# A change to a kernel

A Trainium2 kernel in raw Bass. Each change is traced through the code before it is run; then its result is given, and at the end why.

## The inputs

From the reference program:

~~~python
D_MODEL = 1024
BATCH = 1
SEQ = 512
DEPTH = 2
DEC_BATCH = 8
DEC_SEQ = 1
PAST_LEN = 512
PAGE_SIZE = 128
N_A_LAYERS = DEPTH // 2
N_B_LAYERS = DEPTH - N_A_LAYERS
SSM_EXPAND = 2
SSM_WIDTH = SSM_EXPAND * D_MODEL
SSM_GROUP = 16
SSM_GROUPS = SSM_WIDTH // SSM_GROUP
SSM_STATE = 64
SSM_CHUNK = 128
DT_MIN = 0.001
DT_MAX = 0.1
HEAD_DIM = 64
N_HEADS = D_MODEL // HEAD_DIM
ATTN_WIDTH = N_HEADS * HEAD_DIM
DILATION_GROUPS = ((128, 1), (512, 4), (2048, 16))
N_GROUPS = len(DILATION_GROUPS)
MAX_WINDOW = max(w for w, _ in DILATION_GROUPS)
ALIBI_MAX_EXP = 8.0
RMS_EPS = 1e-6
NEG_INF = -1e30
kernel_name = 'yoco_s5_dilated_alibi_step'
~~~

The reference program's inputs, by name, type and shape:

~~~text
x_prompt: float32 [1, 512, 1024]
x_sample: float32 [8, 1, 1024]
state_s5_re: float32 [1, 8, 128, 64]
state_s5_im: float32 [1, 8, 128, 64]
cache_kv: float32 [8, 512, 2, 16, 64]
a_norm_pre: float32 [1, 1024]
a_w_in: float32 [1, 1024, 4096]
a_lam_re: float32 [1, 128, 64]
a_lam_im: float32 [1, 128, 64]
a_log_dt: float32 [1, 128]
a_b_re: float32 [1, 128, 64, 16]
a_b_im: float32 [1, 128, 64, 16]
a_c_re: float32 [1, 128, 16, 64]
a_c_im: float32 [1, 128, 16, 64]
a_d: float32 [1, 2048]
a_w_glu: float32 [1, 2048, 4096]
a_b_glu: float32 [1, 4096]
a_w_out: float32 [1, 2048, 1024]
a_norm_post: float32 [1, 1024]
kv_norm: float32 [1024]
w_kv: float32 [1024, 2048]
b_norm_pre: float32 [1, 1024]
b_w_in: float32 [1, 1024, 4096]
b_w_out: float32 [1, 1024, 1024]
b_norm_post: float32 [1, 1024]
~~~

## The kernel

This version passes the check below. Parts that the changes do not touch are left out, as marked.

~~~python
import math
from contextlib import ExitStack
import concourse.bass as bass
from concourse import mybir
F32 = mybir.dt.float32
F32R = mybir.dt.float32r
ALU = mybir.AluOpType
ACT = mybir.ActivationFunctionType
AX_X = mybir.AxisListType.X
P = 128
D = 1024
DT = D // P
W2 = 2048
WT = W2 // P
SEQ = 512
# ... lines 16 to 21 stand in the diff
ST = 64
L = 8
NC = SEQ // L
EPS = 1e-6
C_FIRST = NC + 1
C_LAST = C_FIRST + NS
YC = C_LAST
UC = NS + YC
XC = NS + NC
V_APRE, V_APOST, V_KV, V_BPRE, V_BPOST, V_D, V_BGLU = 0, 8, 16, 24, 32, 40, 56
NVEC = 88
N_HEADS = 16
HD = 64
# ... lines 35 to 40 left out
    def at(self, name, shape, offset, dtype=F32):
# ... lines 42 to 47 left out
class Dense:
    def __init__(self, nc, mem, name, units, first):
        def sem(x):
            return nc.alloc_semaphore(f"{name}_{x}")
        self.nc = nc
        self.mem = mem
# ... lines 54 to 75 left out
    def load_first(self, sp, before=None, total=0):
# ... lines 77 to 83 left out
    def split_hi_first(self, act, before=None, total=0):
# ... lines 85 to 102 left out
    def products(self, a, s, xh, xl, k0, first, last, wait_block=None):
        nc, mem = self.nc, self.mem
        for k in range(8):
# ... lines 106 to 108 left out
            for i, (w, x) in enumerate(terms):
                for lo, hi in CUTS:
                    ins = nc.tensor.matmul(
                        mem.acc[a][:, 256 + lo:256 + hi], w[s][:, k, :], x[:, k0 + k, lo:hi],
                        start=first and k == 0 and i == 0, stop=last and k == 7 and i == 2)
        ins.then_inc(self.unit_read, 1)
    def first_tiles(self, pe, xh, xl, wait_block):
        nc, mem = self.nc, self.mem
# ... lines 117 to 119 left out
        for k in range(8):
            wait_block(k)
            for a in range(2):
                for i, (w, x) in enumerate(((mem.wh, xh), (mem.wh, xl), (mem.wl, xh))):
                    for lo, hi in CUTS:
                        ins = nc.tensor.matmul(mem.acc[a][:, 256 + lo:256 + hi], w[a][:, k, :], x[:, k, lo:hi],
                                               start=k == 0 and i == 0, stop=k == 7 and i == 2)
                if k == 7:
                    ins.then_inc(self.unit_read, 1)
    def early_tile(self, pe, xh, xl, wait_block):
        for u in range(2):
            pe.wait_ge(self.lo_ready, u + 3)
            self.products(0, u, xh, xl, 8 * u, u == 0, u == 1, wait_block)
    def tile(self, pe, t, a, turn, xh, xl):
        pe.wait_ge(self.acc_free[a], turn + 1)
# ... lines 135 to 140 stand in the diff
    return w.rearrange("(k p) m -> p k m", p=P)
def cols(i, n=P):
    return bass.ds(i * n, n)
def paired(eng, start, end, body):
    if start % 2:
        body(start, 1, start // 2)
        start += 1
    if end - start >= 4:
        with eng.Fori(start // 2, end // 2) as h:
            body(2 * h, 0, h)
            body(2 * h + 1, 1, h)
    else:
# ... lines 153 to 156 left out
def plan(nc):
    mem = Memory(nc)
    o = 0
    mem.ident, o = mem.at("ident", [P, P], o)
    mem.ones, o = mem.at("ones", [P, P], o)
    mem.vec, o = mem.at("vec", [P, NVEC], o)
    mem.cst, o = mem.at("cst", [P, 8], o)
    o = 2048
    mem.xT, o = mem.at("xT", [P, DT, TOK], o)
    mem.acth_at = o
    mem.acth, o = mem.at("act_hi", [P, WT, TOK], o, F32R)
    mem.actl_at = o
    mem.actl, o = mem.at("act_lo", [P, WT, TOK], o, F32R)
    mem.ring_at = o
    mem.raw, mem.wh, mem.wl = [], [], []
# ... lines 172 to 179 left out
    mem.rest = o
    return mem
class Norm:
    def __init__(self, nc, mem, name, at):
        def sem(x):
            return nc.alloc_semaphore(f"{name}_{x}")
        self.nc, self.mem, self.name = nc, mem, name
        self.sq = []
        self.tmp = []
        for s in range(2):
            t, at = mem.at(f"{name}_sq{s}", [P, TOK], at)
            self.sq.append(t)
        for s in range(2):
            t, at = mem.at(f"{name}_tmp{s}", [P, TOK], at)
            self.tmp.append(t)
        self.root, at = mem.at(f"{name}_root", [P, TOK], at)
        self.rstd, at = mem.at(f"{name}_rstd", [P, TOK], at)
        self.end = at
# ... lines 198 to 203 stand in the diff
        act.wait_ge(self.summed, f + 1)
        act.activation(self.sq[q][:, :], x, ACT.Square).then_inc(self.squared, 1)
    def add(self, pe, f, q, first=False, last=False):
        pe.wait_ge(self.squared, f + 1)
        for h, (lo, hi) in enumerate(CUTS):
            ins = self.nc.tensor.matmul(self.mem.aux[h][:, 0:hi - lo], self.mem.ones[:, :],
                                        self.sq[q][:, lo:hi], start=first, stop=last)
        ins.then_inc(self.summed, 1)
    def fold(self, v, f):
        total = self.tmp[0][:, :]
        v.wait_ge(self.squared, f + 1)
        if f == 1:
            v.tensor_tensor(total, self.sq[0][:, :], self.sq[1][:, :], ALU.add).then_inc(self.summed, 2)
        elif f > 1:
            v.wait_ge(self.summed, f + 2)
# ... lines 219 to 230 stand in the diff
        ins.then_inc(self.rooted, 1)
    def invert(self, v):
        v.wait_ge(self.rooted, 1)
        v.reciprocal(self.rstd[:, :], self.root[:, :]).then_inc(self.rstd_ready, 1)
        v.wait_ge(self.rstd_ready, 1)
    def apply(self, v, gains, first, n0=0):
        mem = self.mem
        def low(f):
            v.wait_ge(self.act_hi, n0 + f + 1)
            v.tensor_tensor(mem.actl[:, first + f, :], self.tmp[f % 2][:, :],
                            mem.acth[:, first + f, :].bitcast(F32), ALU.subtract).then_inc(self.act_lo, 1)
        for f in range(DT):
            if f >= 2:
                v.wait_ge(self.act_lo, n0 + f - 1)
            v.scalar_tensor_tensor(self.tmp[f % 2][:, :], mem.xT[:, f, :], mem.vec[:, gains + f:gains + f + 1],
                                   self.rstd[:, :], ALU.mult, ALU.mult).then_inc(self.scaled, 1)
# ... lines 247 to 250 left out
    def apply_tile(self, v, gains, first, f, n0):
        mem = self.mem
        v.scalar_tensor_tensor(self.tmp[f % 2][:, :], mem.xT[:, f, :], mem.vec[:, gains + f:gains + f + 1],
                               self.rstd[:, :], ALU.mult, ALU.mult).then_inc(self.scaled, 1)
        v.wait_ge(self.act_hi, n0 + f + 1)
        v.tensor_tensor(mem.actl[:, first + f, :], self.tmp[f % 2][:, :],
                        mem.acth[:, first + f, :].bitcast(F32), ALU.subtract).then_inc(self.act_lo, 1)
        v.wait_ge(self.act_lo, n0 + f + 1)
    def apply_tile_hi(self, act, first, f, n0):
        act.wait_ge(self.scaled, n0 + f + 1)
        act.activation(self.mem.acth[:, first + f, :], self.tmp[f % 2][:, :], ACT.Copy).then_inc(self.act_hi, 1)
    def apply_hi(self, act, first, n0=0):
        for f in range(DT):
            act.wait_ge(self.scaled, n0 + f + 1)
            act.activation(self.mem.acth[:, first + f, :], self.tmp[f % 2][:, :], ACT.Copy).then_inc(self.act_hi, 1)
NB = 8
BG = G // NB
BP = BG // 2
def couple(mem, v, a8, b, src, dst, terms, total, chain, n):
    x, y = (mem.XH[:, :, cols(b, BP), i:i + NC - 1:2] for i in (src, dst))
    for z in range(2):
        a = a8[:, z, :, cols(b, BP)].unsqueeze(3).broadcast_to([P, 2, BP, NC // 2])
        ins = v.tensor_tensor(terms[:, z, :, :, :], x, a, ALU.mult)
# ... lines 274 to 279 left out
def intake(nc, mem, ten, dram):
    R = mem.rest
    mem.XH, o = mem.at("XH", [P, 2, NP, YC], R)
    xh_end = o
    mem.Ct, o = mem.at("Ct", [P, 2, NP, CH], o)
    mem.apow, o = mem.at("apow", [P, L + 1, 2, NP], o)
    mem.kts, o = mem.at("kernel_rows", [P, WT, 2 * P - CH], o)
    mem.p3_at = mem.scan_at = o
    mem.Bt, o = mem.at("Bt", [P, 2, NP, CH], o)
    mem.cb, o = mem.at("cb", [P, L, 2, NP], o)
    U = []
    mem.ux_at = o
# ... lines 292 to 300 left out
    mem.a8, o = mem.at("a8_matrix", [P, 2, 2, NP], o)
    xtok, _ = mem.at("xtok", [P, SEQ // P, D], 2048)
# ... lines 303 to 311 left out
    xsam, a = mem.at("xsam", [NS, D], a)
    xsq, _ = mem.at("x_squares", [P, D], mem.acth_at)
# ... lines 314 to 322 left out
    mem.Xs, a = mem.at("Xs", [P, 2, NP, NS], 2048)
    mem.C_early, a = mem.at("c_tab_early", [P, BP, 2, P], a)
    mem.so, a = mem.at("state_out", [P, 2, NS, NP], a)
    mem.srow = [mem.at(f"state_rows{z}", [NP, NS + 1, P], (8192, 2048)[z])[0] for z in range(2)]
# ... lines 327 to 340 left out
    acc, aux = mem.acc, mem.aux
# ... lines 342 to 345 left out
    mem.z_proj = nxt = Dense(nc, mem, "z_proj", 1, [w[:, :, W2 + P * n:W2 + P * n + P] for n in range(2)])
    with ExitStack() as ctx:
        def sem(x):
            return nc.alloc_semaphore(f"intake_{x}")
        v_in, c_in, h_in, l_in, b_in = (sem(x) for x in ("vec_in", "c_in", "h0_in", "lam_in", "b_in"))
        x_in = [sem(f"x_in{t}") for t in range(5)]
        masks, rows, dve = sem("masks"), sem("rows"), sem("dve_chain")
        dt_ready, l_full, v_full, v_moved = sem("dt_ready"), sem("lam_transposed"), sem("vec_transposed"), sem("vec_moved")
        a_in, a_out = sem("act_ask"), sem("act_done")
        summed, rooted, scale = sem("x_summed"), sem("x_rooted"), sem("x_scale_ready")
# ... lines 356 to 360 left out
        mem.chunks_stored = chunks_stored = [sem("chunks_stored0"), sem("chunks_stored1")]
# ... lines 362 to 369 left out
        def _(sp):
            for ri, name in enumerate(("a_lam_re", "a_lam_im")):
# ... lines 372 to 378 left out
            for rows_of, names, landed in ((brow, ("a_b_re", "a_b_im"), b_in), (crow, ("a_c_re", "a_c_im"), c_in)):
                for ri, name in enumerate(names):
# ... lines 381 to 404 left out
            for ri, name in enumerate(("state_s5_re", "state_s5_im")):
# ... lines 406 to 419 left out
        def _(pool):
            pool.memset(mem.ident[:, :], 0.0).then_inc(masks, 1)
            pool.memset(mem.ones[:, :], 1.0)
            pool.memset(ssum[:, :], 1.0)
            pool.memset(mem.cst[:, :], EPS).then_inc(masks, 1)
            pool.wait_ge(masks, 2)
            pool.affine_select(out=mem.ident[:, :], in_=mem.ident[:, :], compare_op=ALU.not_equal, fill=1.0,
# ... lines 427 to 435 left out
        def _(act):
# ... lines 437 to 451 left out
            act.activation(xsq[0:NS, :], xsam[:, :], ACT.Square, accum_out=ssum[0:NS, 4:5]).then_inc(summed, 1)
            act.wait_ge(summed, 1)
            act.activation(sroot[:, :], ssum[:, :], ACT.Sqrt, scale=1.0 / D, bias=mem.cst[:, 0:1]).then_inc(summed, 1)
            for t in range(4):
                act.wait_ge(x_in[t], 32)
                act.wait_ge(summed, t + 2)
                act.activation(xsq[:, :], xtok[:, t, :], ACT.Square, accum_out=ssum[:, t:t + 1]).then_inc(summed, 1)
            act.wait_ge(summed, 6)
            act.activation(sroot[:, :], ssum[:, :], ACT.Sqrt, scale=1.0 / D, bias=mem.cst[:, 0:1]).then_inc(rooted, 1)
            def high(f):
                act.wait_ge(x_full_n, f + 1)
                act.activation(mem.acth[:, f, 0:SEQ], aux[f % 3][:, :], ACT.Copy,
                               scale=mem.vec[:, V_APRE + f:V_APRE + f + 1]).then_inc(act_hi, 1)
# ... lines 465 to 480 left out
            def copy_x(b, r):
                act.wait_ge(x_full, 4 * (b + 2) + r + 1)
                x = aux[2 + r % 2][:, 0:4 * XC].rearrange("p (c z n) -> p c z n", c=2, z=2)
                pair = bass.ds(b * BP + 2 * r, 2)
                act.activation(mem.XH[:, :, pair, 1:NC + 1].rearrange("p z c n -> p c z n"), x[:, :, :, NS:XC], ACT.Copy)
                act.activation(mem.Xs[:, :, pair, :].rearrange("p z c n -> p c z n"), x[:, :, :, 0:NS],
# ... lines 487 to 516 left out
        def _(v):
# ... lines 518 to 523 left out
            dtb = dtr[:, :].unsqueeze(2).broadcast_to([NP, 2, ST])
# ... lines 525 to 527 left out
            v.tensor_copy(lrow[:, 2:4, :], lam[:, :, :]).then_inc(rows, 1)
# ... lines 529 to 547 left out
            v.tensor_copy(mem.vec[:, :], aux[3][:, 0:NVEC]).then_inc(v_moved, 1)
# ... lines 549 to 556 left out
            v.reciprocal(dw[:, 11, :], dw[:, 9, :])
# ... lines 558 to 566 left out
            def powers(n):
                ar, ai = mem.apow[:, 1:n + 1, 0, :], mem.apow[:, 1:n + 1, 1, :]
                br = mem.apow[:, n, 0, :].unsqueeze(1).broadcast_to([P, n, NP])
                bi = mem.apow[:, n, 1, :].unsqueeze(1).broadcast_to([P, n, NP])
# ... lines 571 to 584 left out
            def low(f):
                v.wait_ge(act_hi, f + 2)
                v.scalar_tensor_tensor(mem.actl[:, f, 0:SEQ], aux[f % 3][:, :], mem.vec[:, V_APRE + f:V_APRE + f + 1],
# ... lines 588 to 590 left out
            v.wait_ge(rooted, 1)
            link(v.reciprocal(srstd[:, :], sroot[:, :]))
            v.scalar_tensor_tensor(diag_s[:, :], mem.ident[0:NS, 0:NS], srstd[0:NS, 4:5], mem.ident[0:NS, 0:NS],
                                   ALU.mult, ALU.mult)
            v.tensor_tensor(diag[:, :, :], mem.ident[:, :].unsqueeze(1).broadcast_to([P, 4, P]),
                            srstd[:, 0:4].unsqueeze(2).broadcast_to([P, 4, P]), ALU.mult).then_inc(scale, 1)
            powers(4)
            v.wait_ge(xs_full, 1)
            v.tensor_tensor(xsn[:, :, :], aux[3][:, P:P + DT * NS].rearrange("p (f n) -> p f n", f=DT),
                            mem.vec[:, V_APRE:V_APRE + DT].unsqueeze(2).broadcast_to([P, DT, NS]), ALU.mult).then_inc(xs_scaled, 1)
# ... lines 601 to 610 left out
            def build(b, tab):
                def coef(z):
                    return mem.cb[:, :, z, cols(b, BP)].rearrange("p j c -> p c j").unsqueeze(3).broadcast_to([P, BP, L, CH])
                def inp(z):
                    return mem.Bt[:, z, cols(b, BP), :].unsqueeze(2).broadcast_to([P, BP, L, CH])
# ... lines 616 to 624 left out
            def place_c(b):
                for e in range(2):
                    q = slice(64 * e, 64 * e + 64)
# ... lines 628 to 638 left out
            v.tensor_reduce(skip[:, P - CH:P], mem.ident[:, :].rearrange("p (g i) -> p i g", i=CH), AX_X,
# ... lines 640 to 660 left out
            def copy_k(b):
                v.wait_ge(k_full, b + 1)
                for t in range(2):
                    ins = v.scalar_tensor_tensor(mem.kts[:, bass.ds(2 * b + t, 1), 0:P].rearrange("p o k -> p (o k)"), skip[:, :], mem.vec[:, bass.ds(V_D + 2 * b + t, 1)],
# ... lines 665 to 685 left out
        def _(pe):
# ... lines 687 to 689 left out
            pe.wait_ge(rows, 1)
            for q in range(4):
                ins = nc.tensor.transpose(aux[2][:, NP * q:NP * q + NP], lrow[:, q, :], mem.ident[0:NP, 0:NP])
            ins.then_inc(l_full, 1)
            pe.wait_ge(v_in, 16 * 7)
            nc.tensor.transpose(aux[3][:, 0:NVEC], vrow[:, :], mem.ident[0:NVEC, 0:NVEC]).then_inc(v_full, 1)
# ... lines 696 to 702 left out
            pe.wait_ge(scale, 1)
# ... lines 704 to 718 left out
            for r in range(4):
                for i in range(4):
                    ins = nc.tensor.transpose(aux[r][:, P * i:P * i + P], flat[:, :, 4 * r + i], mem.ident[:, :])
                ins.then_inc(b_full, 1)
            pe.wait_ge(c_in, 32)
            for r in range(4):
                pe.wait_ge(b_moved, r + 1)
                for i in range(4):
                    for e in range(2):
                        ins = nc.tensor.matmul(aux[r][64 * e:64 * e + 64, P * i:P * i + P], crow[:, e, 4 * r + i, :],
                                               mem.ident[:, :], start=True, stop=True)
# ... lines 730 to 739 left out
            def turn(b, tab, r):
                pe.wait_ge(tr_free, 4 * b + r + 1)
                for c in range(2):
                    for z in range(2):
                        ins = nc.tensor.transpose(aux[r % 2][:, 256 * c + P * z:256 * c + P * z + P],
                                                  tab[:, 2 * r + c, z, :], mem.ident[:, :])
# ... lines 746 to 779 left out
            for ri in range(2):
                pe.wait_ge(c_moved, ri + 1)
                for s in range(NS):
                    ins = nc.tensor.transpose(aux[ri][:, NP * s:NP * s + NP], h0row[:, ri, s, :], mem.ident[0:NP, 0:NP])
# ... lines 784 to 803 left out
def c_table(mem, v, b, t1, t2, out, mul, n):
    def power(z):
        return mem.apow[:, 1:L + 1, z, cols(b, BP)].rearrange("p j c -> p c j").unsqueeze(3).broadcast_to([P, BP, L, CH])
    def c(z):
        return mem.Ct[:, z, cols(b, BP), :].unsqueeze(2).broadcast_to([P, BP, L, CH])
# ... lines 809 to 819 left out
def gate_and_scan(nc, mem, ten, dram):
# ... lines 821 to 831 left out
    mem.terms, a = mem.at("couple_terms", [P, 2, 2, BP, NC // 2], a)
    mem.total, a = mem.at("couple_sum", [P, 2, BP, NC // 2], a)
    mem.final_at = a
    terms, total = mem.terms, mem.total
    a, mem.U_early = mem.actl_at + DT * TOK * 4, []
# ... lines 837 to 841 left out
    with ExitStack() as ctx:
        def sem(x):
            return nc.alloc_semaphore(f"scan_{x}")
# ... lines 845 to 887 left out
        def _(v):
# ... lines 889 to 902 left out
            for c in range(NC // 2):
                was = mem.XH[:, :, :, 2 * c].unsqueeze(1).broadcast_to([P, 2, 2, NP])
# ... lines 905 to 920 left out
def outputs(nc, mem, ten, dram):
# ... lines 922 to 939 left out
    mem.glu = nxt = Dense(nc, mem, "glu", 2, [w_glu[:, 8 * n:8 * n + 8, W2:W2 + P] for n in range(2)])
# ... lines 941 to 944 left out
    acc, aux = mem.acc, mem.aux
    with ExitStack() as ctx:
        def sem(x):
            return nc.alloc_semaphore(f"outputs_{x}")
# ... lines 949 to 957 left out
        mem.states_stored = s_out
        block = ctx.enter_context(nc.Block())
        @block.sync
        def _(sp):
# ... lines 962 to 967 left out
            for z, (pn, sn) in enumerate((("p_re", "s_re"), ("p_im", "s_im"))):
# ... lines 969 to 977 left out
        def _(pe):
            def toeplitz(m):
                if m:
                    pe.wait_ge(t_moved, m)
                for j in range(L):
                    ins = nc.tensor.transpose(acc[0][:, P * j:P * j + P], mem.kts[:, m, CH * (7 - j):CH * (7 - j) + P],
                                              mem.ident[:, :])
                ins.then_inc(t_full, 1)
            def products(m):
# ... lines 987 to 999 left out
                for c in range(4):
                    for z in range(2):
                        for e in range(2):
                            q = slice(64 * e, 64 * e + 64)
# ... lines 1004 to 1007 left out
            def state_rows(r):
                pe.wait_ge(ended, r // 3 + 1)
                for i, at in enumerate((0, P, 1024 - P)):
                    z, n = divmod(3 * r + i, NS + 1)
                    nc.tensor.transpose(acc[1][0:NP, at:at + P],
                                        so[:, z, n - 1, :] if n else mem.XH[:, z, :, NC], mem.ident[:, :])
            def rows(m):
# ... lines 1015 to 1021 left out
                nc.tensor.transpose(acc[1][:, 255 + SEQ:256 + TOK], Yt[m % 2][NC:C_LAST, 0, :], mem.ident[NC:C_LAST, NC:C_LAST])
                for j in range(L):
                    ins = nc.tensor.transpose(acc[1][:, 256 + NC * j:256 + NC * j + NC], Yt[m % 2][0:NC, j, :],
                                              mem.ident[0:NC, 0:NC])
                ins.then_inc(r_full, 1)
            toeplitz(0)
            for m in range(WT):
# ... lines 1029 to 1031 left out
                if m:
                    rows(m - 1)
            rows(WT - 1)
# ... lines 1035 to 1037 left out
        def _(act):
# ... lines 1039 to 1058 left out
            def copy_state_rows(r):
                act.wait_ge(r_full, r + 11)
                rows, at = srow[r // 3], 3 * (r % 3)
                act.activation(rows[:, at:at + 2, :],
                               acc[1][0:NP, 0:2 * P].rearrange("p (s m) -> p s m", m=P), ACT.Copy)
                act.activation(rows[:, at + 2, :], acc[1][0:NP, 1024 - P:1024], ACT.Copy).then_inc(s_free, 1)
# ... lines 1065 to 1081 left out
        def _(v):
# ... lines 1083 to 1096 left out
            def final(z):
                hr, hi = (mem.XH[:, y, :, C_FIRST:C_LAST].rearrange("p c s -> p s c") for y in range(2))
                x, y, op = ((hr, hi, ALU.subtract), (hi, hr, ALU.add))[z]
                ar = mem.apow[:, 1, 0, :].unsqueeze(1).broadcast_to([P, NS, NP])
                ai = mem.apow[:, 1, 1, :].unsqueeze(1).broadcast_to([P, NS, NP])
# ... lines 1102 to 1120 left out
def glu(nc, mem, ten, dram):
    o = mem.rest
    mem.yh, o = mem.at("y_hi", [P, WT, TOK], o, F32R)
    mem.yl, o = mem.at("y_lo", [P, WT, TOK], o, F32R)
    mem.glu_end = o
# ... lines 1126 to 1131 left out
    with ExitStack() as ctx:
        def sem(x):
            return nc.alloc_semaphore(f"gate_{x}")
        dn = mem.glu
        w_out = blocks(ten["a_w_out"][0, :, :])
        mem.a_out = nxt = Dense(nc, mem, "a_out", 2, [w_out[:, 8 * n:8 * n + 8, 0:P] for n in range(2)])
# ... lines 1138 to 1168 left out
        def _(act):
# ... lines 1170 to 1172 left out
            def tile(i, s, h, first=False):
# ... lines 1174 to 1182 left out
                act.activation(sg[s][:, :], columns(mem.acc[0]), ACT.Sigmoid,
                               bias=mem.vec[:, bass.ds(V_BGLU + WT + i, 1)]).then_inc(dn.acc_free[0], 1)
# ... lines 1185 to 1194 left out
        def _(v):
            def tile(i, s, h):
                dn.wait_tile(v, 2 * i + 1)
                v.wait_ge(dn.acc_free[0], i + 2)
                v.scalar_tensor_tensor(sg[s][:, :], columns(mem.acc[1]), mem.vec[:, bass.ds(V_BGLU + i, 1)],
# ... lines 1200 to 1211 left out
def residual(nc, mem, name, dn, ten_w, units, xh, xl, gains, o_at, norm_at, natural=False, next_norm=None,
             nxt=None, tokens=None):
    if tokens:
        ot = mem.xT
        xtok, at = mem.at(f"{name}_x", [P, SEQ // P, D], o_at)
        xsam, _ = mem.at(f"{name}_x_sample", [NS, D], at)
    else:
        ot, _ = mem.at(f"{name}_o", [P, DT, TOK], o_at)
    w = blocks(ten_w)
    with ExitStack() as ctx:
        def sem(x):
            return nc.alloc_semaphore(f"{name}_{x}")
        nm = Norm(nc, mem, name + "_post", norm_at)
        added = sem("added")
# ... lines 1226 to 1247 left out
        def _(act):
            def square(m, q, h):
                act.wait_ge(dn.acc_free[q], h + 2)
                nm.square(act, m, q, ot[:, bass.ds(m, 1), :].rearrange("p o n -> p (o n)"))
            def tile(m, a, h, first=False):
                if units == 2:
                    if not first:
                        dn.split_hi(act, 2 * m, 0, m)
                else:
                    dn.split_hi(act, m, a, h)
                if not first:
                    square(m - 2, a, h - 1)
                if units == 2:
                    dn.split_hi(act, 2 * m + 1, 1, m)
            if units == 2:
                tile(1, 1, 0, True)
            paired(act, 2, DT, tile)
            if nxt:
# ... lines 1266 to 1272 stand in the diff
                    next_norm.square(act, f, f % 2, mem.xT[:, f, :])
                next_norm.take_root(act)
        @block.tensor
        def _(pe):
            if units == 1:
                dn.start(pe)
            nm.start(pe)
            if units == 1:
                dn.tile(pe, 0, 0, 0, xh, xl)
            paired(pe, 1, DT, lambda m, a, h: dn.tile(pe, m, a, h, xh, xl))
            nm.add_folded(pe)
            def transpose_x(f):
                if f < 2:
                    pe.wait_ge(dn.acc_free[f % 2], DT // 2 + 1)
                else:
                    pe.wait_ge(added, 2 * f - 2)
                for b in range(4):
                    nc.tensor.transpose(mem.acc[f % 2][:, P * b:P * b + P], xtok[:, b, P * f:P * f + P], mem.ident[:, :])
                nc.tensor.transpose(mem.acc[f % 2][:, SEQ:TOK], xsam[:, P * f:P * f + P],
                                    mem.ident[0:NS, 0:NS]).then_inc(x_full, 1)
            if tokens:
                pe.wait_ge(x_in, 16 * 9)
                for f in range(2):
# ... lines 1296 to 1302 stand in the diff
                    next_norm.add(pe, f, f % 2, f == 0, f == DT - 1)
        @block.vector
        def _(v):
            def tile(m, a, h):
                dn.wait_tile(v, m)
                x = ot[:, bass.ds(m, 1), :].rearrange("p o n -> p (o n)")
                if natural:
                    v.tensor_copy(x[:, 0:SEQ].rearrange("p (j c) -> p j c", j=L),
                                  columns(mem.acc[a])[:, 0:SEQ].rearrange("p (c j) -> p j c", j=L))
                    v.tensor_copy(x[:, SEQ:TOK], columns(mem.acc[a])[:, SEQ:TOK]).then_inc(dn.acc_free[a], 1)
                else:
                    v.tensor_copy(x, columns(mem.acc[a])).then_inc(dn.acc_free[a], 1)
            for m in range(DT):
                tile(m, m % 2, m // 2)
# ... lines 1317 to 1328 stand in the diff
                old = mem.acc[f % 2][:, 0:TOK] if tokens else mem.xT[:, f, :]
                v.tensor_tensor(mem.xT[:, f, :], old, nm.tmp[f % 2][:, :], ALU.add).then_inc(added, 1)
            v.wait_ge(added, 2 * DT)
def ssm_out(nc, mem, ten, dram):
    mem.kv_norm = Norm(nc, mem, "norm_kv", mem.glu_end + 6 * TOK * 4)
    wk = blocks(ten["w_kv"])
    mem.proj = Dense(nc, mem, "proj", 1, [wk[:, :, cols(n)] for n in range(2)])
    residual(nc, mem, "a_out", mem.a_out, ten["a_w_out"][0, :, :], 2, mem.yh, mem.yl, V_APOST, mem.acth_at, mem.glu_end,
             next_norm=mem.kv_norm, nxt=mem.proj, tokens=(ten["x_prompt"][0, :, :], ten["x_sample"][:, 0, :]))
BQ = 3 * DT
TILES = 2 * DT + BQ + DT
SLOTS = 3
# ... lines 1341 to 1348 left out
def mixer(nc, mem, ten, dram):
# ... lines 1350 to 1355 left out
    vT, qT, S, PT = [], [], [], []
# ... lines 1357 to 1360 left out
    knat, _ = mem.at("k_block", [P, 4, D], o)
# ... lines 1362 to 1383 left out
    rows, o = mem.at("sample_rows", [P, P], o)
# ... lines 1385 to 1388 left out
    pick, o = mem.at("sequence_of_row", [P, NS], o)
# ... lines 1390 to 1393 left out
    qb = [mem.at(f"q_spread{n}", [P, HALF, 3, P], at)[0]
          for n, at in enumerate((mem.actl_at, mem.actl_at + 3 * TOK * 4, q_at))]
    at, a = mem.at("k_rows0", [P, HALF, 2, P], mem.actl_at + 3 * TOK * 4 + 3 * HALF * P * 4)
# ... lines 1397 to 1400 left out
    for n, at in enumerate([x + half * i for i in range(4) for x in (mem.rest, k_end, k_end + 4 * half)] +
                           [s_at, s_at + half, q_at, q_at + half]):
        V.append(mem.at(f"v_rows{n}", [P, D], at)[0])
# ... lines 1404 to 1408 left out
    vnew, a = mem.at("v_new", [NS, D], pt_at)
    diag, a = mem.at("p_new_diagonal", [P, P], a)
    pnew, a = mem.at("p_new", [NS, P + 16], a)
    joined = [mem.at("d_joined0", [P, D], a)[0], mem.at("d_joined1", [P, D], vt_at)[0]]
# ... lines 1413 to 1415 left out
    for at in (mem.acth_at, mem.actl_at):
# ... lines 1417 to 1421 left out
    wo = [mem.at(f"w_out{k}", [P, D], raw_at[k])[0] for k in range(DT)]
    wol = [mem.at(f"w_out_lo{k}", [P, D], raw_at[k], F32R)[0] for k in range(DT)]
    woh = [mem.at(f"w_out_hi{k}", [P, D], high_at[k], F32R)[0] for k in range(DT)]
    xr, a = mem.at("x_rows", [P, 5, D], mem.rest)
    prow = []
    for s in range(2):
        t, a = mem.at(f"y_part{s}", [P, D], a)
        prow.append(t)
    grow, a = mem.at("gain_rows", [P, D], a)
    ysq, a = mem.at("y_squares", [P, D], a)
# ... lines 1432 to 1435 left out
    ot, _ = mem.at("attn_out", [P, DT, TOK], mem.acth_at)
    kR, _ = mem.at("k_residue", [P, DT, TOK], mem.acth_at)
    zb, _ = mem.at("zb", [P, DT, TOK], mem.actl_at)
    mem.ylo, _ = mem.at("o_lo", [P, DT, TOK], mem.acth_at, F32R)
    mem.yhi, _ = mem.at("o_hi", [P, DT, TOK], mem.actl_at, F32R)
    acc, aux = mem.acc, mem.aux
    bank = [acc[1][:, 0:512], acc[1][:, 512:1024]]
# ... lines 1443 to 1447 left out
    home = [acc[0], acc[1], mem.pair[1], acc[0], acc[1]]
# ... lines 1449 to 1462 left out
    def spread_at(m):
# ... lines 1464 to 1477 left out
    def unit(n):
        f, r, h = n // 8, n // 2 % 4, n % 2
        return f, h, r, slice(HD * h, HD * h + HD)
    with ExitStack() as ctx:
        def sem(x):
            return nc.alloc_semaphore(f"mix_{x}")
        dn, nm = mem.proj, mem.kv_norm
# ... lines 1485 to 1488 left out
        exped, scaled, summed = sem("exped"), sem("scaled"), sem("prob_sum")
# ... lines 1490 to 1509 left out
        def _(sp):
# ... lines 1511 to 1520 left out
            def tables():
                sp.wait_ge(nm.act_lo, 2 * DT)
# ... lines 1523 to 1525 left out
            def store_new_kv(f):
                sp.wait_ge(smp_moved, 1)
                out = ten["s_kv"][:, SEQ - 1, :, :, :].rearrange("s z h d -> z s (h d)")
                for z in range(2):
                    at = NS * (DT * z + f)
                    sp.dma_start(out[z, :, cols(f)], rows[at:at + NS, :]).then_inc(new_kv, 16)
            def decode_rows(m):
# ... lines 1533 to 1537 left out
                for z, at in enumerate((slice(SEQ - P, SEQ), slice(0, SEQ - 3, 4))):
# ... lines 1539 to 1543 left out
            def spread_q(f):
                sp.wait_ge(qr_out, 16 * f + 16)
                for h in range(2):
                    if f:
                        sp.wait_ge(scored, 6 * f - 3 + 3 * h)
                    to = qb[spread_at(2 * f + h)]
                    sp.dma_start(to[:, :, :, :], dram["q"][f:f + 1, 3 * HALF * h:3 * HALF * h + 3 * HALF, :]
                                 .rearrange("o (s g) d -> o s g d", g=3).broadcast_to([P, HALF, 3, P])
                                 ).then_inc(qb_in[h], 16)
            def v_rows(n):
                s, z = divmod(n, 2)
                at = slice(0, SEQ - 3, 4) if z else slice(SEQ - P, SEQ)
                sp.dma_start(V[n][:, :], cache[s, at, 1, :]).then_inc(v_in[s], 16)
            def small_tables():
                sp.dma_start(drow[:, 0:P], const[:, 1328:1328 + P]).then_inc(c_in, 16)
                sp.dma_start(scol[:, :], const[:, 1328 + P:1331 + P]).then_inc(c_in, 16)
                sp.dma_start(pick[:, :], const[:, 1331 + P:1331 + P + NS]).then_inc(c_in, 16)
# ... lines 1561 to 1599 left out
            def store_rows(n):
                i, at = order.index(n), token[n]
                yp = ten["y_prompt"][0, :, :].rearrange("(c j) d -> j c d", j=L)
                for h in range(2):
                    sp.wait_ge(r_ready, 2 * i + h + 1)
                    half = slice(512 * h, 512 * h + 512)
# ... lines 1606 to 1622 left out
            sp.dma_start(grow[:, :], ten["b_norm_post"][0:1, :].broadcast_to([P, D])).then_inc(g_in, 16)
# ... lines 1624 to 1628 left out
        def _(pool):
            def finish_unit(n):
                pool.wait_ge(summed, n + 1)
# ... lines 1632 to 1653 left out
        def _(pe):
            xk = (mem.acth[:, 0:DT, :], mem.actl[:, 0:DT, :])
            xb = (mem.acth[:, DT:, :], mem.actl[:, DT:, :])
            def turn_rows(m):
                f = m % DT
                pe.wait_ge(kv_ready, m + 1)
                if m < DT:
                    if m >= 1:
                        pe.wait_ge(t_moved, m)
                    for b in range(4):
                        ins = nc.tensor.transpose(aux[0][:, cols(b)], kT[:, f, cols(b)], mem.ident[:, :])
                    ins.then_inc(t_full, 1)
                else:
                    if f >= 1:
                        pe.wait_ge(t_moved, DT + 2 * f)
                    for b in range(4):
                        ins = nc.tensor.transpose(aux[1][:, cols(b)], vT[f % 2][:, cols(b)], mem.ident[:, :])
                    ins.then_inc(t_full, 1)
                    for r in range(4):
                        ins = nc.tensor.transpose(aux[2][:, cols(r)], residue(vT[f % 2][:, :], r), mem.ident[:, :])
                    ins.then_inc(t_full, 1)
            def scores(n):
# ... lines 1676 to 1683 left out
                heads = [(slice(HD * h, HD * h + HD), bank[h]) for h in range(2)]
# ... lines 1685 to 1694 left out
            def turn_probs(n):
# ... lines 1696 to 1698 left out
                for c in range(3):
                    ins = nc.tensor.transpose(aux[n % 2][:, cols(c)], S[n % 4][:, c, :], mem.ident[:, :])
                ins.then_inc(p_full, 1)
            def values(f):
# ... lines 1703 to 1705 left out
                halves = [(PT[h], aux[2][HD * h:HD * h + HD, :], slice(HD * h, HD * h + HD)) for h in range(2)]
# ... lines 1707 to 1717 left out
            def turn_probs_new():
                pe.wait_ge(d_norm, 1)
                pe.wait_ge(p_moved, UNITS)
                nc.tensor.transpose(aux[1][:, 0:P], sc[:, 0:P], mem.ident[:, :])
                nc.tensor.transpose(aux[1][:, P:2 * P], sc[:, P + 1:2 * P + 1], mem.ident[:, :])
                nc.tensor.matmul(aux[1][0:NS, 2 * P:3 * P], pick[:, :], diag[:, :], start=True, stop=True).then_inc(dp_full, 1)
            def value_rows(part):
# ... lines 1725 to 1731 left out
                for c in range(2):
                    out = aux[2 + c - 2 * part]
                    for x in range(3):
                        for s in range(4 * part, 4 * part + 4):
                            head = slice(16 * s, 16 * s + 32)
# ... lines 1737 to 1744 left out
            def pick_heads(part):
# ... lines 1746 to 1748 left out
                for f in range(DT):
                    at = 64 * part + 8 * f
                    ins = nc.tensor.matmul(aux[2][:, at:at + 8], joined[part][:, cols(f)],
                                           mem.ident[:, :].rearrange("p (s h) -> p s h", s=4)[:, :, 2 * f:2 * f + 2],
# ... lines 1753 to 1755 left out
            def turn_new_kv():
                pe.wait_ge(kv_ready, 2 * DT)
                nc.tensor.transpose(aux[3][:, 0:P], kvs[:, :, :, :].rearrange("p z f s -> p (z f s)"),
                                    mem.ident[:, :]).then_inc(smp_full, 1)
            def turn_q(f):
                pe.wait_ge(q_ready, 3 * f + 3)
                pe.wait_ge(smp_moved if f == 0 else qr_moved, max(f, 1))
                for e in range(2):
                    ins = nc.tensor.matmul(aux[3][0:3 * NS, 0:P], qs[:, f, :, :, e].rearrange("p s g -> p (s g)"),
                                           mem.ident[:, :], start=e == 0, stop=e == 1)
                ins.then_inc(qr_full, 1)
            dn.start(pe)
            dn.first_tiles(pe, *xk, lambda k: pe.wait_ge(nm.act_lo, k + 1))
# ... lines 1769 to 1777 left out
            pe.wait_ge(nm.act_lo, 2 * DT)
            for t in range(Q0, TILES):
# ... lines 1780 to 1784 left out
                for k in range(8):
                    terms = ((mem.wh, xb[0]), (mem.wh, xb[1]), (mem.wl, xb[0]))
                    for i, (w, x) in enumerate(terms):
                        for lo, hi in CUTS:
                            ins = nc.tensor.matmul(acc[a][:, 256 + lo:256 + hi], w[t % 2][:, k, :], x[:, k, lo:hi],
# ... lines 1790 to 1808 left out
                if t == Z0 + 3:
# ... lines 1810 to 1812 left out
                    for g in range(3):
                        at = g * (P + 1)
                        nc.tensor.transpose(aux[0][:, at:at + P], scT[:, g, :, :].rearrange("p s h -> p (s h)"),
                                            mem.ident[:, :])
                        ins = nc.tensor.matmul(aux[0][:, at + P:at + P + 1], qkz[:, g, :], mem.ones[:, 0:1],
# ... lines 1818 to 1824 left out
            def out_products(k, i):
                at = token[order[i]]
                for w, x, first, last in ((woh, mem.yhi, True, False), (wol, mem.yhi, False, False),
                                          (woh, mem.ylo, False, True)):
                    for c in range(0, D, 512):
# ... lines 1830 to 1833 left out
            def turn_x(n):
# ... lines 1835 to 1838 left out
                for f in range(DT):
                    ins = nc.tensor.transpose(mem.pair[n % 2][:, cols(f)], mem.xT[:, f, token[n]:token[n] + P],
                                              mem.ident[:, :])
# ... lines 1842 to 1866 left out
        def _(v):
# ... lines 1868 to 1889 left out
            def bias(n):
# ... lines 1891 to 1908 left out
            def invert(n):
                i = n % 8
                v.wait_ge(exped, n + 1)
                v.reciprocal(linv[:, i:i + 1], lsum[:, i:i + 1]).then_inc(summed, 1)
            def move_out(f):
                v.wait_ge(o_full, f + 1)
                v.tensor_copy(ot[:, f, 0:SEQ].rearrange("p (j r c) -> p r j c", j=2, r=4),
                              aux[2][:, :].rearrange("p (r c j) -> p r j c", r=4, j=2)).then_inc(o_moved, 1)
            def gate(f):
                v.wait_ge(z_ready, f + 1)
                v.wait_ge(o_moved, f + 1)
                v.tensor_tensor(ot[:, f, 0:SEQ], ot[:, f, 0:SEQ], zb[:, f, 0:SEQ], ALU.mult).then_inc(gated, 1)
            def low(f):
                v.wait_ge(y_hi, f + 1)
                v.tensor_tensor(mem.ylo[:, f, 0:SEQ], ot[:, f, 0:SEQ], mem.yhi[:, f, 0:SEQ].bitcast(F32),
                                ALU.subtract).then_inc(y_lo, 1)
            def score_keys(m, g):
# ... lines 1926 to 1929 left out
                v.tensor_tensor(prod[:, g, :, :], krow[h][:, :, min(g, 1), :], qb[spread_at(m)][:, :, g, :],
# ... lines 1931 to 1935 left out
            nm.invert(v)
            nm.apply(v, V_KV, 0)
            v.memset(drow[:, P:P + 1], 0.0)
            for m in range(2 * DT):
                kv_tile(m)
                if m < DT:
                    nm.apply_tile(v, V_BPRE, DT, m, DT)
            def new_scores():
                for g in range(3):
                    ins = v.tensor_tensor(
                        qkz[:, g, :].rearrange("p (s f e) -> p f s e", e=2, f=DT), qs[:, :, :, g, :],
                        kvs[:, 0, :, :].unsqueeze(3).broadcast_to([P, DT, NS, 2]), ALU.mult)
                ins.then_inc(qk, 1)
            def softmax():
                v.wait_ge(d_full, 1)
                spans = ((0, P + 1, 1), (P + 1, P + 1, 1), (2 * (P + 1), 33, 4))
                for g, (at, n, step) in enumerate(spans):
# ... lines 1953 to 1966 left out
            def normalize():
                v.wait_ge(d_exp, 1)
                link(v.reciprocal(st[:, 3:4], st[:, 2:3]))
# ... lines 1970 to 1973 left out
                link(v.tensor_scalar(diag[:, :], mem.ident[:, :], sc[:, P:P + 1], None, ALU.mult))
# ... lines 1975 to 1977 left out
            for t in range(Q0, TILES):
                for i in range(SLOTS):
# ... lines 1980 to 1984 left out
                    if n is not None:
                        bias(n)
# ... lines 1987 to 1989 left out
                    if n is not None:
                        invert(n)
# ... lines 1992 to 2016 left out
            for e in range(2):
                half = slice(64 * e, 64 * e + 64)
# ... lines 2019 to 2030 left out
            for i, n in enumerate(order):
                v.wait_ge(r_rooted, i + 1)
                link(v.reciprocal(yrstd[:, i:i + 1], yroot[:, i:i + 1]))
                v.wait_ge(xr_moved, n + 1)
                for h in range(2):
                    half = slice(512 * h, 512 * h + 512)
# ... lines 2037 to 2044 left out
        def _(act):
            def move_rows(m):
# ... lines 2047 to 2051 left out
                else:
                    for i, dst in enumerate((vnat, vres)):
# ... lines 2054 to 2056 left out
            def move_new_kv():
                act.wait_ge(smp_full, 1)
                act.activation(rows[:, :], aux[3][:, 0:P], ACT.Copy).then_inc(smp_moved, 1)
# ... lines 2060 to 2067 left out
            def q_tile(t):
# ... lines 2069 to 2077 left out
                for e in range(2):
                    half = slice(HD * e, HD * e + HD)
                    act.activation(qs[half, f, :, g, e], x[half, SEQ:TOK], ACT.Copy, scale=HD ** -0.5)
                act.activation(by_residue(qT[f % 2][:, g, :]),
                               x[:, 0:SEQ].rearrange("p (j r c) -> p j r c", j=2, r=4), ACT.Copy,
                               scale=HD ** -0.5).then_inc(q_ready, 1)
# ... lines 2084 to 2094 left out
            def exps(n):
# ... lines 2096 to 2098 left out
                act.activation(x, x, ACT.Exp, scale=-1.0, bias=nmin[:, i:i + 1],
# ... lines 2100 to 2107 left out
            def high(f):
                act.wait_ge(gated, f + 1)
                act.activation(mem.yhi[:, f, 0:SEQ], ot[:, f, 0:SEQ], ACT.Copy).then_inc(y_hi, 1)
# ... lines 2111 to 2115 left out
            def move_x(n):
                act.wait_ge(xr_full, n + 1)
                act.activation(xr[:, n, :], mem.pair[n % 2][:, :], ACT.Copy).then_inc(xr_moved, 1)
            nm.apply_hi(act, 0)
            act.wait_ge(dn.landed[0], 32)
            act.activation(mem.wh[2][:, :, :], mem.raw[0][:, :, :], ACT.Copy).then_inc(dn.hi_ready, 1)
            for t in range(2 * DT):
                if t:
                    dn.split_hi(act, t + 2, t % 2, t // 2 + 1)
                if t < DT:
                    nm.apply_tile_hi(act, DT, t, DT)
                for m in turned_at(t):
                    move_rows(m)
            for t in range(Q0, TILES):
# ... lines 2130 to 2150 left out
                if t == Z0 + 4:
                    act.wait_ge(d_min, 1)
                    act.activation(sc[:, :], sc[:, :], ACT.Exp, bias=st[:, 1:2], accum_out=st[:, 2:3]).then_inc(d_exp, 1)
# ... lines 2154 to 2171 left out
            for i in range(5):
# ... lines 2173 to 2175 left out
                act.activation(yroot[:, i:i + 1], ysum[:, i:i + 1], ACT.Sqrt, scale=1.0 / D,
                               bias=mem.cst[:, 0:1]).then_inc(r_rooted, 1)
# ... lines 2178 to 2180 left out
OUTS = [("y_prompt", (1, SEQ, D)), ("y_sample", (NS, 1, D)), ("p_re", (1, 1, G, ST)), ("p_im", (1, 1, G, ST)),
        ("p_kv", (1, SEQ, 2, N_HEADS, HD)), ("s_re", (1, NS, G, ST)), ("s_im", (1, NS, G, ST)),
        ("s_kv", (NS, SEQ, 2, N_HEADS, HD))]
def trunk(nc, ten, phases=99):
    mem = plan(nc)
# ... lines 2186 to 2191 left out
    with ExitStack() as ctx:
        mem.acc = [ctx.enter_context(nc.psum_tensor(f"acc{a}", [P, 1024], F32)) for a in range(2)]
        mem.pair = [ctx.enter_context(nc.psum_tensor(f"aux{a}", [P, 1024], F32)) for a in range(2)]
        mem.aux = [mem.pair[a // 2][:, 512 * (a % 2):512 * (a % 2) + 512] for a in range(4)]
        mem.cache_moved = nc.alloc_semaphore("cache_moved")
# ... lines 2197 to 2202 left out
def constants(np):
    far = np.float32(-1e30)
    n = np.arange(P)
    at = 4 * (n % 32)[:, None, None] + np.arange(4)[None, :, None]
# ... lines 2207 to 2211 left out
    slopes = -np.broadcast_to(np.array(SLOPE, np.float64).reshape(1, 3 * N_HEADS), (P, 3 * N_HEADS))
    row = np.broadcast_to((n[None, :] - P), (P, P))
    steps = np.array([1.0, 4.0, 4.0]).reshape(3, 1)
    d_slopes = np.tile((np.array(SLOPE, np.float64) * steps).T, (NS, 1))
    pick = (n[:, None] // N_HEADS == np.arange(NS)[None, :]).astype(np.float32)
    return np.concatenate(tabs + [slopes, row, d_slopes, pick], axis=1).astype(np.float32)
# ... lines 2218 to 2234 left out
~~~

## The check

Each version is built for the chip and then run in the instruction-level simulator with its race detector on. The run must end, and the outputs must be finite and agree with the reference within bounds. A version can fail by a data race, a semaphore race, a deadlock, NaN or inf, wrong values, a read of memory that it has not written, or a refusal by the build. The simulator fills memory that was never written with NaN and refuses most reads of bytes that still belong to an earlier tile.

## Change 1, to the kernel above

~~~diff
--- before.py
+++ after.py
@@ -16,6 +16,7 @@
 NS = 8
 TOK = SEQ + NS
 CUTS = ((0, 256), (256, TOK))
+QUARTER = TOK // 4
 G = 128
 NP = G // 2
 CH = 16
@@ -135,6 +136,8 @@
         for u in range(self.units):
             slot = u if self.units == 2 else a
             self.multiply(pe, self.units * t + u, slot, a, xh, xl, 8 * u, u == 0, u == self.units - 1)
+def in_halves(x):
+    return x.rearrange("p (h n) -> p h n", h=2)
 def columns(acc):
     return acc[:, 256:256 + TOK]
 def blocks(w):
@@ -198,6 +201,8 @@
         self.squared, self.summed = sem("squared"), sem("summed")
         self.rooted, self.rstd_ready = sem("rooted"), sem("rstd_ready")
         self.scaled, self.act_hi, self.act_lo = sem("scaled"), sem("act_hi"), sem("act_lo")
+        self.rstd_spread = sem("rstd_spread")
+        self.spread_at = mem.pair[1][:, :].rearrange("p (h n) -> p h n", h=2)[:, :, 0:2 * QUARTER]
     def start(self, pe):
         pe.sem_inc(self.summed, 2)
     def square(self, act, f, q, x):
@@ -219,12 +224,28 @@
             v.tensor_tensor(total, total, self.sq[f % 2][:, :], ALU.add).then_inc(self.summed, 1)
     def add_folded(self, pe):
         pe.wait_ge(self.summed, DT + 2)
-        for h, (lo, hi) in enumerate(CUTS):
-            ins = self.nc.tensor.matmul(self.mem.aux[h][:, 0:hi - lo], self.mem.ones[:, :],
-                                        self.tmp[0][:, lo:hi], start=True, stop=True)
+        for c in range(4):
+            rows = slice(32 * c, 32 * c + 32)
+            ins = self.nc.tensor.matmul(self.mem.aux[0][rows, 0:QUARTER], self.mem.ones[:, rows],
+                                        self.tmp[0][:, QUARTER * c:QUARTER * c + QUARTER], start=True, stop=True)
         ins.then_inc(self.summed, 1)
-    def take_root(self, act, folded=0):
-        act.wait_ge(self.summed, DT + 2 + folded)
+    def take_root_folded(self, act):
+        act.wait_ge(self.summed, DT + 3)
+        act.activation(self.root[:, 0:QUARTER], self.mem.aux[0][:, 0:QUARTER], ACT.Sqrt,
+                       scale=1.0 / D, bias=self.mem.cst[:, 0:1]).then_inc(self.rooted, 1)
+    def invert_folded(self, v):
+        v.wait_ge(self.rooted, 1)
+        v.reciprocal(self.rstd[:, 0:QUARTER], self.root[:, 0:QUARTER]).then_inc(self.rstd_ready, 1)
+        v.wait_ge(self.rstd_spread, 1)
+    def spread(self, pe):
+        pe.wait_ge(self.rstd_ready, 1)
+        for c in range(4):
+            pick = self.mem.ident[:, 32 * c:32 * c + 1].broadcast_to([P, P])
+            ins = self.nc.tensor.matmul(self.spread_at[:, c // 2, QUARTER * (c % 2):QUARTER * (c % 2) + QUARTER],
+                                        pick, self.rstd[:, 0:QUARTER], start=True, stop=True)
+        ins.then_inc(self.rstd_spread, 1)
+    def take_root(self, act):
+        act.wait_ge(self.summed, DT + 2)
         for h, (lo, hi) in enumerate(CUTS):
             ins = act.activation(self.root[:, lo:hi], self.mem.aux[h][:, 0:hi - lo], ACT.Sqrt,
                                  scale=1.0 / D, bias=self.mem.cst[:, 0:1])
@@ -1266,7 +1287,7 @@
                 nxt.split_hi_first(act, dn, units * DT)
             for m in range(DT - 2, DT):
                 square(m, m % 2, m // 2)
-            nm.take_root(act, 1)
+            nm.take_root_folded(act)
             if next_norm:
                 for f in range(DT):
                     act.wait_ge(added, 2 * f + 2)
@@ -1296,7 +1317,7 @@
                     transpose_x(f)
             if next_norm:
                 next_norm.start(pe)
-                pe.wait_ge(nm.rooted, 1)
+                nm.spread(pe)
                 for f in range(DT):
                     if tokens and f + 2 < DT:
                         transpose_x(f + 2)
@@ -1317,12 +1338,13 @@
                 if m:
                     nm.fold(v, m - 1)
             nm.fold(v, DT - 1)
-            nm.invert(v)
+            nm.invert_folded(v)
             for f in range(DT):
                 if f >= 2:
                     v.wait_ge(added, 2 * f - 2)
-                v.scalar_tensor_tensor(nm.tmp[f % 2][:, :], ot[:, f, :], mem.vec[:, gains + f:gains + f + 1],
-                                       nm.rstd[:, :], ALU.mult, ALU.mult).then_inc(added, 1)
+                v.scalar_tensor_tensor(in_halves(nm.tmp[f % 2][:, :]), in_halves(ot[:, f, :]),
+                                       mem.vec[:, gains + f:gains + f + 1], nm.spread_at, ALU.mult,
+                                       ALU.mult).then_inc(added, 1)
                 v.wait_ge(added, 2 * f + 1)
                 if tokens:
                     v.wait_ge(x_full, f + 1)
~~~

### Trace

1. The hunks in order.
 - `QUARTER = TOK // 4` = 520 // 4 = 130.
 - `in_halves` views [P, 520] as [P, 2, 260].
 - `Norm.__init__` gains the semaphore `rstd_spread` and a view `spread_at` of `mem.pair[1]`, which covers `aux[2]` and `aux[3]`.
 - `add_folded` writes four 32-row strips of `aux[0]`, columns 0:130, in place of `aux[0]` and `aux[1]`.
 - `take_root_folded`, `invert_folded` and `spread` are new; `take_root` loses `folded`.
 - In `residual`, ACT calls `take_root_folded`, PE replaces `pe.wait_ge(nm.rooted, 1)` with `nm.spread(pe)`, V calls `invert_folded`, and the scaling reads `nm.spread_at` from PSUM.

2. Shapes. `pair[1]` is [P, 1024], seen as [P, 2, 512] and cut to [P, 2, 260], so half 0 is columns 0:260 of `aux[2]` and half 1 is 0:260 of `aux[3]`. Quarter c goes to half c // 2 at offset 130 * (c % 2): c=0 at 0:130, c=1 at 130:260, c=2 at 0:130 of `aux[3]`, c=3 at 130:260. Element n of TOK therefore sits at half n // 260, offset n % 260, exactly what `in_halves` gives for `tmp` and `ot`. Each matmul output is 520 bytes inside one 2 KiB bank.

3. Do the four sums in `add_folded` produce a full, correct tile? For c=0, `ones[:, 0:32]` is the stationary operand (K=128, M=32), and the moving operand is `tmp[0][:, 0:130]`. Rows 0:32 of `aux[0]` each receive the sum over all 128 partitions for tokens 0..129. For c=3, rows 96:128 receive tokens 390..519, ending at 520. All 128 rows by 130 columns are written before ACT reads `aux[0][:, 0:130]`. Each `start=True` clears bits only in the 32-partition quadrant that it writes, and no sum depends on another.

4. Is an output at partition 96 legal? The Trainium skill on TensorE says that the output's start partition is the column tile, and it lists 0/32/64/96. M=32 fits one column group. `ones` is declared F32 and so is `tmp`. Whether the builder adds a narrower rule for 96 is not visible; the printed lines give no reason for a refusal.

5. Semaphore `summed` for `nm`. `nm.start` adds 2. `fold(1)` adds 2, giving 4. Folds 2 to 7 add 1 each, giving 10 = DT + 2, the value that `add_folded` awaits. Only the last of its four matmuls increments, giving 11 = DT + 3, which `take_root_folded` awaits. Could the first three still be unfinished then? The skill's TensorE page states that matmuls complete in program order, packed tiles included, so one increment on the last covers all four.

6. `invert_folded` and `spread`. ACT increments `rooted` to 1; V waits for it, writes `rstd[:, 0:130]` on all partitions and raises `rstd_ready` to 1. PE waits for 1 and reads those same 130 columns. The rest of `rstd` and `root` stays unwritten in this Norm; `invert_folded` and `spread` read only 0:130, and the scaling no longer reads `rstd`. The unwritten part has no reader.

7. Arithmetic of the spread. `pick` is column 32c of `ident` repeated 128 times by a zero step in the free dimension, so pick[k, m] is 1 only for k = 32c. The product gives every row m the value rstd[32c, n], which is quarter c by step 3. For c=2 this is partition 64, holding tokens 260..389, stored in `aux[3]` 0:130: correct. The other 127 terms are zero times finite roots. `ident` is still live, since `transpose_x` uses it in the same block.

8. Two spread matmuls share a bank, both with `start=True`: does c=1 damage c=0? It clears c=0's bits but leaves its data, by the skill's PSUM page, and nothing accumulates afterwards. V sees the data.

9. Deadlock. PE order: `add_folded`, then `transpose_x(0)` and `transpose_x(1)`, then `next_norm.start`, then `spread`. The first two transposes wait for `dn.acc_free` at 5, raised by V's tile copies, which precede the last fold. V waits on `rstd_spread` before any scaling. Nothing that PE awaits before `spread` comes from V after that wait. Then `transpose_x(2)` awaits `added` at 2; V's f=0 trip gives 1, passes `x_full` at 1, then gives 2. A middle trip, f=4, awaits `added` at 6, which PE's squares and V's trips reach in turn. No cycle arises. With `next_norm` absent `spread` would never run, but the one printed call, in `ssm_out`, passes `mem.kv_norm`.

10. What did the removed `pe.wait_ge(nm.rooted, 1)` protect? `next_norm.add` for f=0 overwrites `aux[0]`, which ACT reads for the root, but it also waits for `squared`, which ACT raises after that read. Now PE passes `rstd_ready` at 1 first, V raised it only after `rooted` at 1, and ACT raised that on completing its read. The order holds transitively. `aux[1]` has no reader left from `nm`.

11. Other users of `pair[1]` during the scaling. PE writes `acc` for the transposes and `aux[0]`, `aux[1]` for `next_norm.add`; ACT reads SBUF for its squares and later `aux[0]`, `aux[1]` for the root. No printed line of `residual` touches `aux[2]` or `aux[3]`, so no bank is shared with V's reads. `outputs` and `mixer` use those banks in other blocks. In `mixer`, `turn_rows` reaches `aux[2]` after `kv_ready`, while V's last read here lies before `v.wait_ge(added, 2 * DT)`.

12. `tmp[0]` reuse: V's first scaling overwrites the folded sum. V has passed `rstd_spread`, raised by a PE matmul later than all four in `add_folded`, so those reads are over.

13. Legality of the scaling: one PSUM tensor input, one SBUF tensor input, an SBUF pointer scalar, SBUF output, all starting at partition 0 and fp32. The limit of one PSUM tensor input is respected. The read spans two banks, with no writer on either.

14. One extra semaphore is made per Norm, two Norms in the printed lines; the semaphore total cannot be formed from them.

15. Weighing: no fault was found in order, values or coverage. The riskiest new access is V's read of `spread_at`, closed by `v.wait_ge(self.rstd_spread, 1)` on the last spread matmul. The reuse of `aux[0]` is closed by `pe.wait_ge(self.rstd_ready, 1)`. What remains is an unseen builder rule on partition 96 or on the zero-step stationary operand. The forecast is a pass.

Verdict before the run: it passes the check (chance of passing: 83 in 100).

### Result

The version passed the check. It also gave the right result on a Trainium2 chip.

## Why change 1 passed

A near version failed with a data race:

~~~text
PsumBankConflict: PSUM bank conflict (core 0): PE WRITE(aux1) and the earlier PE WRITE(aux1) both use PSUM bank 6, partitions 0-31, and nothing orders them: the earlier instruction is PE instruction #6686 and engine PE is only synchronized with PE instructions through #6675. PSUM collision: two Tensor Engine matmuls from different row tiles (stationary operands at SBUF partitions 0 and 32, tiling mode 32x128) write the same PSUM bank quadrant (partitions 0-127 and 0-127) without ordering. The PE array runs different row tiles of one tiling mode concurrently; on trn2 this is NRT error 1004 (PSUM_COLLISION) at 4 or more fp32 columns per matmul and silently wrong sums at 1-2 columns.
[cut]
~~~

From that version to this one:

~~~diff
--- before.py
+++ after.py
@@ -241,7 +241,7 @@
         pe.wait_ge(self.rstd_ready, 1)
         for c in range(4):
-            row = slice(32 * c, 32 * c + 1)
+            pick = self.mem.ident[:, 32 * c:32 * c + 1].broadcast_to([P, P])
             ins = self.nc.tensor.matmul(self.spread_at[:, c // 2, QUARTER * (c % 2):QUARTER * (c % 2) + QUARTER],
-                                        self.mem.ones[row, :], self.rstd[row, 0:QUARTER], start=True, stop=True)
+                                        pick, self.rstd[:, 0:QUARTER], start=True, stop=True)
         ins.then_inc(self.rstd_spread, 1)
     def take_root(self, act):
~~~

The likeliest break is `spread`. It issues four matmuls with no wait between them, and c=0 and c=1 both write the first half of `mem.pair[1]`, while c=2 and c=3 share the second half.

The line that keeps this right is `pick = self.mem.ident[:, 32 * c:32 * c + 1].broadcast_to([P, P])`, used with `self.rstd[:, 0:QUARTER]`. Both operands span all 128 partitions, so every matmul uses the whole row extent of the array. No two different row tiles exist, and queue order is enough between the writes.

The near version took one row, `self.mem.ones[row, :]` and `self.rstd[row, 0:QUARTER]`, with `row` starting at 32 * c. Its c=0 and c=1 stationary operands start at partitions 0 and 32. The message names exactly these two row tiles, in mode 32x128, both writing bank 6 of `aux1`, the tensor behind `mem.pair[1]`.

The deciding rule is in the message and in the Trainium skill's PSUM page: different row tiles of one tiling mode may not write one PSUM bank quadrant at the same time, and software must order them. The identity column picks the same `rstd` row with 127 zero terms.

`add_folded` also shares one bank, but its strips lie in four different quadrants and its operands span all rows. The near version on a chip: not run.

The trace in hindsight. The forecast was right, but the risk that the near version exposes was never raised. Step 8 asked whether two spread matmuls in one bank harm each other, and answered only for the clearing of written-bits; it did not ask whether they use different row tiles. Step 7 states the needed fact, a column of `ident` over all partitions, for values only. Steps 2 to 7, 10 and 12 close placement, sums, semaphore counts and buffer reuse. One clause of step 9 is false: the squares run on ACT, not PE, and in the printed lines only V raises `added`; its conclusion that no cycle arises still holds. Step 11's remark on `outputs` rested on left-out lines. The result settles the doubts of steps 4 and 15 about partition 96 and the zero-step operand, and the semaphore total of step 14.

To carry over. When several matmuls with no wait between them write one PSUM bank, check the start partition and row count of their SBUF operands: different row tiles may collide in a shared quadrant, while operands spanning all 128 partitions leave no such pair.
